# Retention sample path reworked: fp32 query-state product on four column tiles, zero-padded key blocks, shared normalise and gate helpers

A Trainium2 kernel in Tile, reviewed for correctness before it was run.

## The reference

~~~python
import jax, jax.numpy as jnp
from jax import lax
import numpy as np
D_MODEL = 1024
BATCH = 1
SEQ = 512
DEPTH = 2
DEC_BATCH = 8
DEC_SEQ = 8
PAST_LEN = 4096
PAGE_SIZE = 128
N_MIXERS = 2
N_RET_LAYERS = (DEPTH + 1) // 2
N_POOL_LAYERS = DEPTH // 2
RET_HEADS = 4
RET_DK = D_MODEL // RET_HEADS
RET_DV = 2 * D_MODEL // RET_HEADS
RET_CHUNK = 128
ROPE_BASE = 10000.0
POOL_WINDOWS = (2, 4, 8, 16)
POOL_GROUPS = len(POOL_WINDOWS)
POOL_GC = D_MODEL // POOL_GROUPS
POOL_BUF = max(POOL_WINDOWS) - 1
N_MEM = 256
X_HEADS = 4
X_HEAD_DIM = D_MODEL // X_HEADS
D_FF = 2816
CONV_W = 3
NORM_EPS = 1e-6
GN_EPS = 1e-5
kernel_name = 'retention_pool_hybrid_decode_step'
F32 = jnp.float32
def rmsnorm(x, g):
    xf = x.astype(F32)
    y = xf * lax.rsqrt(jnp.mean(xf * xf, axis=-1, keepdims=True) + NORM_EPS)
    return (y * g.astype(F32)).astype(x.dtype)
def rope(x, pos):
    d = x.shape[-1]
    inv = 1.0 / (ROPE_BASE ** (jnp.arange(0, d, 2, dtype=F32) / d))
    ang = pos[:, None] * inv[None, :]
    cos = jnp.cos(ang)[None, :, None, :]
    sin = jnp.sin(ang)[None, :, None, :]
    xf = x.astype(F32)
    x1, x2 = xf[..., : d // 2], xf[..., d // 2:]
    return jnp.concatenate([x1 * cos - x2 * sin, x2 * cos + x1 * sin], axis=-1)
def log_decay():
    return jnp.log(1.0 - 2.0 ** (-5.0 - jnp.arange(RET_HEADS, dtype=F32)))
def retention_chunks(q, k, v, s0, chunk):
    B, L, H, dk = q.shape
    dv = v.shape[-1]
    n = L // chunk
    lg = log_decay()
    idx = jnp.arange(chunk, dtype=F32)
    rel = idx[:, None] - idx[None, :]
    inner = jnp.where(rel[None] >= 0, jnp.exp(jnp.maximum(rel, 0.0)[None] * lg[:, None, None]), 0.0)
    q_dec = jnp.exp((idx + 1.0)[None, :] * lg[:, None])[..., None]
    k_dec = jnp.exp((chunk - 1.0 - idx)[None, :] * lg[:, None])[..., None]
    c_dec = jnp.exp(chunk * lg)[:, None, None]
    def blocks(t):
        return t.reshape(B, n, chunk, H, t.shape[-1]).transpose(1, 0, 3, 2, 4)
    def step(s, inp):
        qc, kc, vc = inp
        scores = jnp.einsum('bhqd,bhkd->bhqk', qc, kc) * inner
        o = jnp.einsum('bhqk,bhkv->bhqv', scores, vc) + jnp.einsum('bhqd,bhdv->bhqv', qc * q_dec, s)
        s = s * c_dec + jnp.einsum('bhkd,bhkv->bhdv', kc * k_dec, vc)
        return s, o
    s, o = lax.scan(step, s0, (blocks(q), blocks(k), blocks(v)))
    o = o.transpose(1, 0, 3, 2, 4).reshape(B, L, H, dv)
    return o, s
def retention_mixer(h, pos, s0, w_in, gn_g, w_out):
    B, L, _ = h.shape
    hk = RET_HEADS * RET_DK
    hv = RET_HEADS * RET_DV
    proj = h @ w_in
    q = rope(proj[..., :hk].reshape(B, L, RET_HEADS, RET_DK), pos)
    k = rope(proj[..., hk:2 * hk].reshape(B, L, RET_HEADS, RET_DK), pos) * (RET_DK ** -0.5)
    v = proj[..., 2 * hk:2 * hk + hv].reshape(B, L, RET_HEADS, RET_DV).astype(F32)
    g = proj[..., 2 * hk + hv:].astype(F32)
    chunk = min(RET_CHUNK, L)
    o, s = retention_chunks(q, k, v, s0.astype(F32), chunk)
    mu = jnp.mean(o, axis=-1, keepdims=True)
    var = jnp.mean(jnp.square(o - mu), axis=-1, keepdims=True)
    o = ((o - mu) * lax.rsqrt(var + GN_EPS)).reshape(B, L, hv) * gn_g.astype(F32)
    out = (jax.nn.silu(g) * o).astype(h.dtype) @ w_out
    return out, s
def pool_mixer(h, pos, buf, w_group, scale):
    B, L, D = h.shape
    P = POOL_BUF
    ext = jnp.concatenate([buf.astype(h.dtype), h], axis=1)
    ef = ext.astype(F32)
    cs = jnp.concatenate([jnp.zeros((B, 1, D), F32), jnp.cumsum(ef, axis=1)], axis=1)
    outs = []
    for gi, w in enumerate(POOL_WINDOWS):
        sl = slice(gi * POOL_GC, (gi + 1) * POOL_GC)
        win_sum = cs[:, P + 1:P + L + 1, sl] - cs[:, P + 1 - w:P + L + 1 - w, sl]
        cnt = jnp.minimum(pos + 1.0, float(w))
        outs.append(win_sum / cnt[None, :, None])
    pooled = jnp.concatenate(outs, axis=-1) - h.astype(F32)
    mixed = jnp.einsum('blgc,gcd->blgd', pooled.reshape(B, L, POOL_GROUPS, POOL_GC), w_group.astype(F32))
    out = mixed.reshape(B, L, D) * scale.astype(F32)
    return out.astype(h.dtype), ext[:, -P:]
def mem_kv(mem, g, wk, wv):
    B, M, _ = mem.shape
    hm = rmsnorm(mem, g)
    k = (hm @ wk).reshape(B, M, X_HEADS, X_HEAD_DIM)
    v = (hm @ wv).reshape(B, M, X_HEADS, X_HEAD_DIM)
    return k, v
def cross_attn(h, k, v, wq, wo):
    B, L, _ = h.shape
    q = (h @ wq).reshape(B, L, X_HEADS, X_HEAD_DIM)
    s = jnp.einsum('blhd,bmhd->bhlm', q.astype(F32), k.astype(F32)) * (X_HEAD_DIM ** -0.5)
    p = jax.nn.softmax(s, axis=-1)
    o = jnp.einsum('bhlm,bmhd->blhd', p, v.astype(F32)).reshape(B, L, D_MODEL)
    return o.astype(h.dtype) @ wo
def conv_ffn(h, buf, w_up, cw, cb, w_down):
    L = h.shape[1]
    u = h @ w_up
    ext = jnp.concatenate([buf.astype(u.dtype), u], axis=1)
    c = cb
    for j in range(CONV_W):
        c = c + cw[j] * ext[:, j:j + L]
    a, gate = c[..., :D_FF], c[..., D_FF:]
    y = (a * jax.nn.silu(gate)) @ w_down
    return y, ext[:, -(CONV_W - 1):]
def trunk(x, pos, ret_s0, pool_b0, conv_b0, mem_k, mem_v, w_ret_in, ret_gn, w_ret_out, pool_w, pool_scale,
          w_xq, w_xo, w_up, conv_w, conv_b, w_down, norm_mix, norm_xattn, norm_ffn, norm_final):
    new_ret, new_pool, new_conv = [], [], []
    for i in range(DEPTH):
        j = i // N_MIXERS
        h = rmsnorm(x, norm_mix[i])
        if i % N_MIXERS == 0:
            out, s = retention_mixer(h, pos, ret_s0[j], w_ret_in[j], ret_gn[j], w_ret_out[j])
            new_ret.append(s)
        else:
            out, b = pool_mixer(h, pos, pool_b0[j], pool_w[j], pool_scale[j])
            new_pool.append(b)
        x = x + out
        x = x + cross_attn(rmsnorm(x, norm_xattn[i]), mem_k[i], mem_v[i], w_xq[i], w_xo[i])
        y, cbuf = conv_ffn(rmsnorm(x, norm_ffn[i]), conv_b0[i], w_up[i], conv_w[i], conv_b[i], w_down[i])
        new_conv.append(cbuf)
        x = x + y
    return rmsnorm(x, norm_final), jnp.stack(new_ret), jnp.stack(new_pool), jnp.stack(new_conv)
def setup_inputs(seed: int = 0) -> dict:
    key = jax.random.key(seed)
    ks = jax.random.split(key, 32)
    nrm = lambda k, shape, s: jax.random.normal(k, shape, F32) * s
    hk = RET_HEADS * RET_DK
    hv = RET_HEADS * RET_DV
    return {
        'x_prompt': nrm(ks[0], (BATCH, SEQ, D_MODEL), 1.0),
        'x_sample': nrm(ks[1], (DEC_BATCH, DEC_SEQ, D_MODEL), 1.0),
        'mem_prompt': nrm(ks[2], (BATCH, N_MEM, D_MODEL), 1.0),
        'cache_mem_k': nrm(ks[3], (DEPTH, DEC_BATCH, N_MEM, X_HEADS, X_HEAD_DIM), 1.0),
        'cache_mem_v': nrm(ks[4], (DEPTH, DEC_BATCH, N_MEM, X_HEADS, X_HEAD_DIM), 1.0),
        'state_ret': nrm(ks[5], (N_RET_LAYERS, DEC_BATCH, RET_HEADS, RET_DK, RET_DV), 0.1),
        'cache_pool': nrm(ks[6], (N_POOL_LAYERS, DEC_BATCH, POOL_BUF, D_MODEL), 1.0),
        'cache_ffn_conv': nrm(ks[7], (DEPTH, DEC_BATCH, CONV_W - 1, 2 * D_FF), 1.0),
        'w_ret_in': nrm(ks[8], (N_RET_LAYERS, D_MODEL, 2 * hk + 2 * hv), D_MODEL ** -0.5),
        'ret_gn': 1.0 + nrm(ks[9], (N_RET_LAYERS, hv), 0.02),
        'w_ret_out': nrm(ks[10], (N_RET_LAYERS, hv, D_MODEL), hv ** -0.5),
        'pool_w': nrm(ks[11], (N_POOL_LAYERS, POOL_GROUPS, POOL_GC, POOL_GC), POOL_GC ** -0.5),
        'pool_scale': 1.0 + nrm(ks[12], (N_POOL_LAYERS, D_MODEL), 0.02),
        'norm_mem': 1.0 + nrm(ks[13], (DEPTH, D_MODEL), 0.02),
        'w_xq': nrm(ks[14], (DEPTH, D_MODEL, D_MODEL), D_MODEL ** -0.5),
        'w_xk': nrm(ks[15], (DEPTH, D_MODEL, D_MODEL), D_MODEL ** -0.5),
        'w_xv': nrm(ks[16], (DEPTH, D_MODEL, D_MODEL), D_MODEL ** -0.5),
        'w_xo': nrm(ks[17], (DEPTH, D_MODEL, D_MODEL), D_MODEL ** -0.5),
        'w_up': nrm(ks[18], (DEPTH, D_MODEL, 2 * D_FF), D_MODEL ** -0.5),
        'conv_w': nrm(ks[19], (DEPTH, CONV_W, 2 * D_FF), CONV_W ** -0.5),
        'conv_b': nrm(ks[20], (DEPTH, 2 * D_FF), 0.02),
        'w_down': nrm(ks[21], (DEPTH, D_FF, D_MODEL), D_FF ** -0.5),
        'norm_mix': 1.0 + nrm(ks[22], (DEPTH, D_MODEL), 0.02),
        'norm_xattn': 1.0 + nrm(ks[23], (DEPTH, D_MODEL), 0.02),
        'norm_ffn': 1.0 + nrm(ks[24], (DEPTH, D_MODEL), 0.02),
        'norm_final': 1.0 + nrm(ks[25], (D_MODEL,), 0.02),
    }
def reference(x_prompt, x_sample, mem_prompt, cache_mem_k, cache_mem_v, state_ret, cache_pool, cache_ffn_conv,
              w_ret_in, ret_gn, w_ret_out, pool_w, pool_scale, norm_mem, w_xq, w_xk, w_xv, w_xo,
              w_up, conv_w, conv_b, w_down, norm_mix, norm_xattn, norm_ffn, norm_final):
    B = x_prompt.shape[0]
    pos_p = jnp.arange(x_prompt.shape[1], dtype=F32)
    pos_s = PAST_LEN + jnp.arange(x_sample.shape[1], dtype=F32)
    kvs = [mem_kv(mem_prompt, norm_mem[i], w_xk[i], w_xv[i]) for i in range(DEPTH)]
    mem_k_p = jnp.stack([kv[0] for kv in kvs])
    mem_v_p = jnp.stack([kv[1] for kv in kvs])
    ret0 = jnp.zeros((N_RET_LAYERS, B, RET_HEADS, RET_DK, RET_DV), F32)
    pool0 = jnp.zeros((N_POOL_LAYERS, B, POOL_BUF, D_MODEL), x_prompt.dtype)
    conv0 = jnp.zeros((DEPTH, B, CONV_W - 1, 2 * D_FF), x_prompt.dtype)
    y_prompt, ret_p, pool_p, conv_p = trunk(
        x_prompt, pos_p, ret0, pool0, conv0, mem_k_p, mem_v_p, w_ret_in, ret_gn, w_ret_out, pool_w, pool_scale,
        w_xq, w_xo, w_up, conv_w, conv_b, w_down, norm_mix, norm_xattn, norm_ffn, norm_final)
    y_sample, ret_s, pool_s, conv_s = trunk(
        x_sample, pos_s, state_ret, cache_pool, cache_ffn_conv, cache_mem_k, cache_mem_v, w_ret_in, ret_gn,
        w_ret_out, pool_w, pool_scale, w_xq, w_xo, w_up, conv_w, conv_b, w_down, norm_mix, norm_xattn,
        norm_ffn, norm_final)
    return (y_prompt, y_sample, ret_p, ret_s.astype(state_ret.dtype), pool_p, pool_s, conv_p, conv_s, mem_k_p, mem_v_p)
_drawn_inputs = setup_inputs
def setup_inputs(seed=0):
    import zlib
    import numpy as np
    out = dict(_drawn_inputs(seed))
    spreads = {}
    factors = {'ret_gn': 4.584,
     'pool_scale': 13.235,
     'norm_mem': 2.781,
     'conv_b': 3.324,
     'norm_xattn': 8.0,
     'norm_final': 21.797,
     'norm_ffn': 2.732}
    for name, (base, spread) in spreads.items():
        noise = np.random.default_rng([zlib.crc32(name.encode()), seed]).standard_normal(out[name].shape)
        drawn = base * np.exp(spread * noise) if base else spread * noise
        out[name] = __import__('jax').numpy.asarray(drawn.astype(out[name].dtype))
    for name, factor in factors.items():
        out[name] = (out[name] * factor).astype(out[name].dtype)
    return out
~~~

## The kernel before

This version passed the check below.

Parts that the change does not touch are left out, as marked.

~~~python
from contextlib import ExitStack
import numpy as np
import concourse.bacc as bacc
import concourse.bass as bass
import concourse.tile as tile
from concourse import mybir
from concourse.bass_utils import run_bass_kernel_spmd
F32 = mybir.dt.float32
F32R = mybir.dt.float32r
AF = mybir.ActivationFunctionType
ALU = mybir.AluOpType
AX = mybir.AxisListType
PSUM = bass.MemoryType.PSUM
DRAM = bass.MemoryType.DRAM
D = 1024
L = 512
B = 8
T = 8
NS = B * T
NT = NS + L
NH = NT // 2
KT = D // 128
H = 4
DK = 256
DV = 512
XD = 256
NM = 256
DFF = 2816
NJ = DFF // 128
POOLW = (2, 4, 8, 16)
PB = 15
EPS = 1e-6
GN_EPS = 1e-5
EXT = 10 * B + 2 + L
PEXT = (PB + T) * B + PB + L
PS0 = (PB + T) * B
G_MIX, G_XA, G_FFN, G_MEM, G_FIN, G_GN, G_PS = 0, 16, 32, 48, 64, 72, 88
A0 = 224
def const_tables():
# ... lines 40 to 42 left out
    pos = np.concatenate([np.tile(4096 + np.arange(T, dtype=np.float32), B), np.arange(L, dtype=np.float32)])
# ... lines 44 to 110 left out
def body(ctx, tc, a, cdec):
# ... lines 112 to 116 left out
    def open_pool(stack, name, bufs=1, **kw):
        return stack.enter_context(tc.tile_pool(name=name, bufs=bufs, reuse_waits="tile", **kw))
# ... lines 119 to 127 left out
    def acc():
        return P.acc.tile([128, 1024], F32, tag="acc", name=nm("acc"))
    def tp():
        return P.tp.tile([128, 512], F32, tag="tp", name=nm("tp"))
    def new(p, shape, tag, dt=F32, **kw):
        return p.tile(shape, dt, tag=tag, name=nm(tag), **kw)
    def cols(ap):
# ... lines 135 to 137 left out
        return n
    def mm(out, lhsT, rhs, start, stop):
        i = nc.tensor.matmul(out, lhsT, rhs, start=start, stop=stop)
        if not wv.inside:
# ... lines 142 to 146 left out
    def mm3(out, lh, ll, rh, rl, start, stop):
        mm(out, lh, rh, start, False)
        mm(out, lh, rl, False, False)
        mm(out, ll, rh, False, stop)
    def split(hi, lo, src, scale=None, lo_pool=False):
        if scale is None:
            act.copy(hi, src)
# ... lines 154 to 168 left out
    class W:
        pool = first = None
        lo = 0
    def load_w(src, shape):
        raw = new(W.pool, shape, "wraw", bufs=W.raw_bufs)
        dma.dma_start(out=raw, in_=src)
# ... lines 175 to 177 left out
        return wh, wl
    def w_cols(w, r0, nk, c0):
        return load_w(w[r0:r0 + nk * 128, c0:c0 + 128].rearrange("(k p) c -> p k c", p=128), [128, nk, 128])
    def w_rows(w, r0, nk, c0, n):
        return load_w(w[r0:r0 + nk * 128, c0:c0 + n].rearrange("(k p) c -> p k c", p=128), [128, nk, n])
    HALF = ((A0, 0), (A0 + NH, NH))
# ... lines 184 to 192 left out
    class Task:
        def __init__(self, load, run, lead=False):
            self.load, self.run, self.lead = load, run, lead
    def run_tasks(tasks, then=None):
        w = W.first or tasks[0].load()
        W.first = None
        for i, t in enumerate(tasks):
# ... lines 200 to 204 left out
            w = nxt if last or nxt is not None else tasks[i + 1].load()
    def project(cols_, xk, evac, nk=KT, r0=0, lead=False):
        tasks = []
        def one(i):
# ... lines 209 to 232 left out
        return tasks + [one(k) for k in range(i, len(cols_))]
    def rstd_pow(out, ss, n, rows, p, scale, eps):
        v = new(p, [128, 8], "rp_v", bufs=2)
        dve.tensor_scalar(out=v[:rows, :n], in0=ss, scalar1=scale, scalar2=eps, op0=ALU.mult, op1=ALU.add)
# ... lines 237 to 239 left out
    def broadcast_rstd(rt, p):
# ... lines 241 to 249 left out
        for c in range(4):
            mm(ps[:, 128 * c:128 * c + 128], ones, dg[:, NS + 128 * c:NS + 128 * c + 128], True, True)
        act.copy(rstd_bc[:, NS:], ps)
    def tok_rstd(rt, sq, p):
        ps = tp()
        for c in range(5):
            o = chunk(c)[1]
            mm(ps[:, c:c + 1], sq[:, o:o + 128], ones[:, 0:1], True, True)
        rstd_pow(rt, ps[:, 0:5], 5, 128, p, 1.0 / D, EPS)
    xt = {}
    class Norm:
        def __init__(self, gcol=None):
            self.gcol, self.xhl, self.sq = gcol, None, None
        def square(self, kt):
            p, xk = xt["pool"], xt["x"][:, kt]
            if self.sq is None:
                self.sq = new(p, [128, NT], "sqacc")
                act.activation(self.sq, xk, AF.Square)
            else:
                t = new(p, [128, NT], "qt", bufs=2)
                act.activation(t, xk, AF.Square)
                dve.tensor_tensor(out=self.sq, in0=self.sq, in1=t, op=ALU.add)
        def split(self, kt):
            if self.xhl is None:
                self.xhl = new(gp, [128, 2, KT, NT], "xhl", F32R)
            split(self.xhl[:, 0, kt], self.xhl[:, 1, kt], xt["x"][:, kt], scale=gv[:, self.gcol + kt:self.gcol + kt + 1])
        def feed(self, kt):
            if self.gcol is not None:
                self.split(kt)
            self.square(kt)
        def xk(self, kt):
            return self.xhl[:, 0, kt], self.xhl[:, 1, kt]
        def rstd(self, wait):
            p = xt["pool"]
            yield wait
            rt = new(p, [128, 5], "rt_tok", bufs=2)
# ... lines 286 to 290 left out
    def add_x(norm=None):
        def evac(i, ps):
            x = xt["x"]
            dve.tensor_tensor(out=x[:, i], in0=x[:, i], in1=flat(ps), op=ALU.add)
            if norm is not None:
                norm.feed(i)
        return evac
    def mem_prep(l, p, st):
# ... lines 299 to 306 left out
        for kp in range(KT // 2):
            ps = tp()
            for j in range(2):
                for c in range(2):
                    transpose(ps[:, j * 256 + c * 128:j * 256 + c * 128 + 128],
                              mraw[c][:, (2 * kp + j) * 128:(2 * kp + j + 1) * 128], ident)
            for j in range(2):
                kt = 2 * kp + j
                split(mT[:, 0, kt], mT[:, 1, kt], ps[:, j * 256:(j + 1) * 256],
                      scale=gv[:, G_MEM + 8 * l + kt:G_MEM + 8 * l + kt + 1])
            yield 0.5
        for c in range(2):
# ... lines 319 to 322 left out
    def mem_tasks(l, p, st):
        tasks = []
        for w, (src, out) in enumerate((("w_xk", "o_mem_k"), ("w_xv", "o_mem_v"))):
            for nh in range(2):
                hold = {}
                for kp in range(4):
                    def run(wt, w=w, out=out, nh=nh, kp=kp, hold=hold):
                        if kp == 2 and "side" in st:
                            wv.join(st["side"])
                        mT = st["mT"]
# ... lines 333 to 343 left out
                        if kp == 3:
                            ev = new(p, [128, 2, 512], "m4k", bufs=3)
                            for c in range(2):
                                act.activation(ev[:, c], ps[:, c * 512:(c + 1) * 512], AF.Copy, scale=st["rm"][:, c:c + 1])
                            for dst in (a[out][l, 0].rearrange("m h d -> m (h d)"), kv_dram[l][w]):
                                dma.dma_start(out=dst[:, 512 * nh:512 * nh + 512].rearrange("(c p) d -> p c d", p=128),
                                              in_=ev)
                    tasks.append(Task(lambda src=src, kp=kp, nh=nh: w_rows(a[src][l], 256 * kp, 2, 512 * nh, 512), run))
        return tasks
    sR = ctx.enter_context(ExitStack())
# ... lines 354 to 356 left out
    sM = ExitStack()
    W.pool = open_pool(sM, "wM")
    W.raw_bufs, W.hl_bufs = 4, 3
    mp = open_pool(sM, "mp")
    pool.memset(ones, 1.0)
    pool.memset(mhalf, -0.5)
    st0 = {}
    prep0 = mem_prep(0, mp, st0)
    dma.dma_start(out=ident, in_=a["c_eye"])
    vec = new(mp, [96, 128], "vec")
    dma.dma_start(out=vec, in_=a["p_vec"])
    next(prep0)
    mtasks0 = mem_tasks(0, mp, st0)
    W.first = mtasks0[0].load()
    next(prep0)
    ps = tp()
    transpose(ps[:, 0:96], vec, ident[:96, :96])
    dve.tensor_copy(gv, ps[:, 0:96])
    next(prep0)
# ... lines 376 to 378 left out
    def prologue():
        xr = []
        ss = new(mp, [128, 5], "xss")
        for c in range(5):
            t = new(mp, [128, D], "xr", bufs=5)
            r, _ = chunk(c)
            src = a["x_sample"].rearrange("b t d -> (b t) d") if c == 0 else a["x_prompt"][0, 128 * (c - 1):128 * c]
            dma.dma_start(out=t[:r], in_=src)
            xr.append(t)
            if c < 4:
# ... lines 389 to 392 left out
        for kt in range(KT):
            transpose(ps[:, 64 * kt:64 * kt + 64], xr[0][:NS, kt * 128:(kt + 1) * 128], ident[:NS, :NS])
        psv = ps.rearrange("p (k t) -> p k t", k=KT)
        xg = new(mp, [128, KT, NS], "xg")
        dve.tensor_copy(xT[:, :, 0:NS], psv)
        dve.tensor_tensor(out=xg, in0=xT[:, :, 0:NS], in1=gv[:, G_MIX:G_MIX + KT].unsqueeze(2).to_broadcast([128, KT, NS]),
                          op=ALU.mult)
        split(xhl[:, 0, :, 0:NS], xhl[:, 1, :, 0:NS], xg)
        for kt in range(KT):
            yield 1.5
            ps = tp()
            for c in range(1, 5):
                transpose(ps[:, 128 * (c - 1):128 * c], xr[c][:, kt * 128:(kt + 1) * 128], ident)
            split(xhl[:, 0, kt, NS:], xhl[:, 1, kt, NS:], ps, scale=gv[:, G_MIX + kt:G_MIX + kt + 1])
            dve.tensor_copy(xT[:, kt, NS:], ps)
            dma.dma_start(out=x_dram[:, kt], in_=xT[:, kt])
        for c in range(5):
            r, _ = chunk(c)
            junk = new(mp, [128, D], "m4k", bufs=3)
            act.activation(junk[:r], xr[c][:r], AF.Square, accum_out=ss[:r, c:c + 1])
        rstd_pow(rtok[:NS, 0:1], ss[:NS, 0:1], 1, NS, mp, 1.0 / D, EPS)
        rstd_pow(rtok[:, 1:5], ss[:, 1:5], 4, 128, mp, 1.0 / D, EPS)
        yield 5.0
        yield from broadcast_rstd(rtok, mp)
    wv.spawn(prologue(), 2.0)
    def first_A():
        W.pool, W.raw_bufs, W.hl_bufs = wA, 2, 2
        return w_cols(a["w_ret_in"][0], 0, KT, 0)
    wv.run(run_tasks(mtasks0, first_A))
    wv.drain()
    sM.close()
    ap1 = open_pool(sR, "ap1", side="right")
    sA = ExitStack()
    ap = open_pool(sA, "ap")
    w_in, w_out = a["w_ret_in"][0], a["w_ret_out"][0]
    tab = new(ap, [128, 532], "tab")
    dma.dma_start(out=tab, in_=a["c_tab"][:, 0:532])
    cs = new(ap1, [128, 2, NT], "cs")
    dma.dma_start(out=cs, in_=a["c_rope"])
    for i in range(2):
        dve.tensor_tensor(out=cs[:, i], in0=cs[:, i], in1=rstd_bc, op=ALU.mult)
    sel_f = new(ap, [NS, 4, 128], "At", bufs=2)
    dma.dma_start(out=sel_f, in_=a["c_tab"][0:NS, 640:1152].rearrange("p (a b) -> p a b", a=4))
    sel = new(ap, [NS, 4, 128], "sel", F32R)
    act.copy(sel, sel_f)
    xs = new(ap1, [128, KT, 128], "xs", F32R)
    for hl in range(2):
        pool.tensor_copy(xs[:, :, 64 * hl:64 * hl + 64], f(xhl[:, hl, :, 0:NS]))
    Z = new(ap, [128, 2, 1088], "Z", F32R)
    pool.memset(f(Z), 0.0)
    Zv = Z.rearrange("p k (b s) -> p k b s", s=136)
    AOFF = (0, 512, 896, 1152)
    hd = [dict() for _ in range(H)]
    y3 = {}
    def rope_evac(i, ps, s):
        p = flat(ps)
        if i == 0:
            s["r"] = new(ap1, [128, 2, NT], "r")
            s["t"] = new(ap1, [128, NT], "rt", bufs=2)
            dve.tensor_tensor(out=s["t"], in0=p, in1=cs[:, 1], op=ALU.mult)
            dve.tensor_tensor(out=s["r"][:, 0], in0=p, in1=cs[:, 0], op=ALU.mult)
            return
        r, t = s["r"], new(ap1, [128, NT], "rt", bufs=2)
        dve.tensor_tensor(out=t, in0=p, in1=cs[:, 1], op=ALU.mult)
        dve.tensor_tensor(out=r[:, 1], in0=p, in1=cs[:, 0], op=ALU.mult)
        pool.tensor_tensor(out=r[:, 0], in0=r[:, 0], in1=t, op=ALU.subtract)
        pool.tensor_tensor(out=r[:, 1], in0=r[:, 1], in1=s["t"], op=ALU.add)
    def gn_stats(o, rows):
        st = new(ap, [128, 6], "gn_st", bufs=2)
        mv = new(ap, [128, 2], "gn_mv", bufs=3)
        rs = new(ap, [128, 1], "gn_rs", bufs=3)
        dve.bn_stats(st[:rows], o)
        dve.bn_aggr(mv[:rows], st[:rows])
        rstd_pow(rs[:rows], mv[:rows, 1:2], 1, rows, ap, 1.0, GN_EPS)
        return mv, rs
    def gate_out(h, on, rows, c0):
        ps = tp()
        sg = hd[h]["sg"]
        for i in range(4):
            transpose(ps[:, rows * i:rows * (i + 1)], on[:rows, 128 * i:128 * i + 128], ident[:rows, :rows])
        y = new(ap, [128, 4, 128], "yt", bufs=2)
        dve.tensor_tensor(out=y[:, :, :rows], in0=ps[:, :4 * rows].rearrange("p (i t) -> p i t", i=4),
                          in1=sg[:, :, c0:c0 + rows], op=ALU.mult)
        if h < 3:
            dma.dma_start(out=y_dram[:, 4 * h:4 * h + 4, c0:c0 + rows], in_=y[:, :, :rows])
        else:
            for i2 in range(2):
                t = y3[i2]
                split(t[:, 0, :, c0:c0 + rows], t[:, 1, :, c0:c0 + rows], y[:, 2 * i2:2 * i2 + 2, :rows])
    def keys_side(h):
        s = hd[h]
        r, khl, qhl = s["rk"], s["khl"], s["qhl"]
        yield 4.5
        ks = new(ap, [128, 2, 128], "ks", F32R)
        for hl in range(2):
            pool.tensor_copy(ks[:, :, 64 * hl:64 * hl + 64], f(khl[:, hl, :, 0:NS]))
        s["kt_s"] = kt_s = new(ap, [NS, 2, 256], "kt_s", F32R)
        ps = tp()
        for k2 in range(2):
            transpose(ps[:NS, 128 * k2:128 * k2 + 128], r[:, k2, 0:NS], ident)
        split(kt_s[:, 0], kt_s[:, 1], ps[:NS, 0:256], scale=tab[:NS, 528 + h:529 + h])
        yield 1.0
        s["kd"] = kd = new(ap1, [128, 2, 4, 256], "kdA", F32R)
        for c2 in range(2):
            ps = tp()
            for j in range(2):
                c = 2 * c2 + j
                for k2 in range(2):
                    transpose(ps[:, 256 * j + 128 * k2:256 * j + 128 * k2 + 128],
                              r[:, k2, NS + 128 * c:NS + 128 * c + 128], ident)
            for j in range(2):
                c = 2 * c2 + j
                split(kd[:, 0, c], kd[:, 1, c], ps[:, 256 * j:256 * j + 256],
                      scale=tab[:, 512 + 4 * h + c:512 + 4 * h + c + 1])
            yield 1.5
        ps = tp()
        for k2 in range(2):
            for hl in range(2):
                mm(ps[:, :NS], ks[:, k2], qhl[:, hl, k2, 0:NS], k2 + hl == 0, k2 + hl == 2)
        t1 = new(ap, [NS, NS], "sc1", bufs=2)
        act.copy(t1, ps[64:128, :NS])
        dve.tensor_tensor(out=t1, in0=ps[0:64, :NS], in1=t1, op=ALU.add)
        dve.tensor_tensor(out=t1, in0=t1, in1=tab[:NS, 256 + 64 * h:320 + 64 * h], op=ALU.mult)
        s["As"] = As = new(ap, [NS, 128], "As", F32R)
        split(As[:, 0:64], As[:, 64:128], t1)
    def mid_side(h):
        s = hd[h]
        kd, vhl, vs, kt_s, khl, qhl = s["kd"], s["vhl"], s["vs"], s["kt_s"], s["khl"], s["qhl"]
        yield 1.5
        for k2 in range(2):
            ps = tp()
            for c in range(4):
                cc = slice(128 * k2, 128 * k2 + 128)
                mm3(ps, kd[:, 0, c, cc], kd[:, 1, c, cc], vhl[:, 0, c], vhl[:, 1, c], c == 0, c == 3)
                yield 0.0
            sp = new(ap, [128, DV], "S", bufs=7)
            act.copy(sp, ps)
            dma.dma_start(out=a["o_ret_p"][0, 0, h, 128 * k2:128 * k2 + 128], in_=sp)
        s["kst"] = kst = new(ap, [128, 2, 256], "kst", F32R)
        s["vst"] = vst = new(ap, [128, 2, DV], "vst", F32R)
        for w, (src, dst, n) in enumerate(((kt_s, kst, 256), (vs, vst, DV))):
            for j in range(2):
                ps = tp()
                rr = slice(32 * j, 32 * j + 32)
                for hl in range(2):
                    mm(ps[:, :n], sel[rr, 2 * w + hl], src[rr, hl], hl == 0, hl == 1)
                act.copy(dst[:, j], ps[:, :n])
            yield 0.5
        s["bl"] = wv.spawn(b_side(h), 0.5)
        s["A"] = A = new(ap1, [128, 2, 1280], "kdA", F32R)
        for kc in range(4):
            n = L - 128 * kc
            ps = tp()
            for k2 in range(2):
                c0 = NS + 128 * kc
                mm3(ps[:, :n], khl[:, 0, k2, c0:c0 + 128], khl[:, 1, k2, c0:c0 + 128], qhl[:, 0, k2, c0:NT],
                    qhl[:, 1, k2, c0:NT], k2 == 0, k2 == 1)
            t2 = new(ap, [128, 512], "At", bufs=2)
            dve.tensor_tensor(out=t2[:, :n], in0=ps[:, :n], in1=s["dt"][:, :n], op=ALU.mult)
            split(A[:, 0, AOFF[kc]:AOFF[kc] + n], A[:, 1, AOFF[kc]:AOFF[kc] + n], t2[:, :n], lo_pool=True)
            yield 1.0
    def b_side(h):
        s = hd[h]
        As, vs, kst, vst = s["As"], s["vs"], s["kst"], s["vst"]
        S, hl_ = {}, {}
        def state(t, u):
            return t[0, u // 2, h, 128 * (u % 2):128 * (u % 2) + 128]
        def load(u):
            if u < 2 * B:
                S[u] = new(ap, [128, DV], "S", bufs=7)
                dma.dma_start(out=S[u], in_=state(a["state_ret"], u))
        def prep(u):
            if u < 2 * B:
                hl_[u] = [new(ap, [128, DV], t, F32R, bufs=3) for t in ("Sh", "Sl")]
                split(*hl_[u], S[u], lo_pool=True)
        for u in range(7 - 1):
            load(u)
        yield 3.5
        prep(0)
        yield 1.0
        prep(1)
        pso = tp()
        for hl in range(2):
            mm(pso, As, vs[:, hl], hl == 0, False)
        yield 0.3
        for u in range(2 * B):
            load(u + 7 - 1)
            prep(u + 2)
            b, k2 = divmod(u, 2)
            g, j = b % 4, b // 4
            psu = tp()
            mm(psu, kst[32 * g:32 * g + 32, j, 128 * k2:128 * k2 + 128], vst[32 * g:32 * g + 32, j], True, True)
            for i, t in enumerate(hl_.pop(u)):
                mm(pso, Z[:, k2, 128 * b:128 * b + 128], t, False, u == 2 * B - 1 and i == 1)
            Su = S.pop(u)
            dve.scalar_tensor_tensor(out=Su, in0=Su, scalar=cdec[h], in1=psu, op0=ALU.mult, op1=ALU.add)
            dma.dma_start(out=state(a["o_ret_s"], u), in_=Su)
            yield 1.9
        t0 = new(ap, [NS, DV], "At", bufs=2)
        act.copy(t0, pso[64:128])
        dve.tensor_tensor(out=t0, in0=pso[0:64], in1=t0, op=ALU.add)
        mv, rs = gn_stats(t0, NS)
        dve.tensor_scalar(out=t0, in0=t0, scalar1=mv[:NS, 0:1], scalar2=rs[:NS], op0=ALU.subtract, op1=ALU.mult)
        yield 5.5
        gate_out(h, t0, NS, 0)
    def out_side(h):
        s = hd[h]
        A, vhl = s["A"], s["vhl"]
        ons = {}
        for qc in range(5):
            if qc < 4:
                ps = tp()
                for kc in range(qc + 1):
                    o = AOFF[kc] + 128 * (qc - kc)
                    mm3(ps, A[:, 0, o:o + 128], A[:, 1, o:o + 128], vhl[:, 0, kc], vhl[:, 1, kc], kc == 0, kc == qc)
                mv, rs = gn_stats(ps, 128)
                ons[qc] = on = new(ap, [128, 512], "on", bufs=2)
                nb = new(ap, [128, 1], "gn_nb", bufs=3)
                dve.tensor_scalar(out=nb, in0=mv[:, 0:1], scalar1=rs, scalar2=-1.0, op0=ALU.mult, op1=ALU.mult)
                act.activation(on, ps, AF.Identity, scale=rs, bias=nb)
                yield 6.0
            if qc > 0:
                gate_out(h, ons.pop(qc - 1), 128, NS + 128 * (qc - 1))
                yield 0.5
    def xk0(kt):
        return xhl[:, 0, kt], xhl[:, 1, kt]
    yk = {}
    def y_load(ft, hi, lo):
        yr = new(ap1, [128, NT], "yr", bufs=2)
        dma.dma_start(out=yr, in_=y_dram[:, ft])
        split(hi, lo, yr)
        yk[ft] = hi, lo
    def y2_side():
        yield 3.0
        for ft, tag in ((8, "xs"), (9, "cs"), (10, "r")):
            t = new(ap1, [128, 2, NT], tag, F32R)
            y_load(ft, t[:, 0], t[:, 1])
            yield 1.5
        y_load(11, *(new(ap1, [128, NT], "rt", F32R, bufs=2) for _ in range(2)))
    def head_tasks(h):
        s = hd[h]
        sq_, sk_ = {}, {}
        def ev_q(i, ps):
            if i == 0 and h > 0:
                wv.join(hd[h - 1]["mid"])
            rope_evac(i, ps, sq_)
            if i == 1:
                s["dt"] = dt = new(ap, [128, 512], "dt")
                dma.dma_start(out=dt, in_=a["c_dtab"][:, h])
                s["qhl"] = qhl = new(ap1, [128, 2, 2, NT], "qhl", F32R)
                split(qhl[:, 0], qhl[:, 1], sq_["r"])
                s["tq"] = tq = new(ap, [128, 2, NS], "tq")
                for k2 in range(2):
                    dve.tensor_tensor(out=tq[:, k2], in0=sq_["r"][:, k2, 0:NS], in1=tab[:, 64 * h:64 * h + 64], op=ALU.mult)
        def ev_k(i, ps):
            rope_evac(i, ps, sk_)
            if i == 1:
                s["rk"] = sk_["r"]
                s["khl"] = khl = new(ap1, [128, 2, 2, NT], "khl", F32R)
                split(khl[:, 0], khl[:, 1], sk_["r"])
                if h > 0:
                    wv.join(hd[h - 1]["bl"], hd[h - 1]["out"])
                split(Zv[:, :, :, 0:8], Zv[:, :, :, 64:72], s["tq"].rearrange("p k (b t) -> p k b t", t=T))
                s["keys"] = wv.spawn(keys_side(h))
        tasks = project([(w_in, 256 * h), (w_in, 256 * h + 128)], xk0, ev_q)
        tasks += project([(w_in, D + 256 * h), (w_in, D + 256 * h + 128)], xk0, ev_k)
        for kp in range(4):
            def run(wt, kp=kp):
                wh, wl = wt
                if kp == 0:
                    s["pv"] = [acc(), acc()]
                    s["pvs"] = tp()
                pv, pvs = s["pv"], s["pvs"]
                def one(c, j):
                    kt = 2 * kp + j
                    cs_ = slice(NS + 128 * c, NS + 128 * c + 128)
                    mm3(pv[c // 2][:, 512 * (c % 2):512 * (c % 2) + 512], xhl[:, 0, kt, cs_], xhl[:, 1, kt, cs_],
                        wh[:, j], wl[:, j], kt == 0, kt == KT - 1)
                for c in range(4):
                    for j in range(2):
                        one(c, j)
                        yield
                for j in range(2):
                    kt = 2 * kp + j
                    mm(pvs, xs[:, kt], wh[:, j], kt == 0, False)
                    mm(pvs, xs[:, kt], wl[:, j], False, kt == KT - 1)
                yield
                if kp < 3:
                    return
                wv.join(s["keys"])
                s["vhl"] = vhl = new(ap1, [128, 2, 4, DV], "vhl", F32R)
                s["vs"] = vs = new(ap, [NS, 2, DV], "vs", F32R)
                for c in range(4):
                    split(vhl[:, 0, c], vhl[:, 1, c], pv[c // 2][:, 512 * (c % 2):512 * (c % 2) + 512],
                          scale=rtok[:, c + 1:c + 2])
                t0 = new(ap, [NS, DV], "At", bufs=2)
                act.copy(t0, pvs[64:128])
                dve.tensor_tensor(out=t0, in0=pvs[0:64], in1=t0, op=ALU.add)
                split(vs[:, 0], vs[:, 1], t0, scale=rtok[:NS, 0:1])
                s["mid"] = wv.spawn(mid_side(h), 1.5)
                if h == 3:
                    s["y2"] = wv.spawn(y2_side())
            tasks.append(Task(lambda kp=kp: w_rows(w_in, 256 * kp, 2, 2 * D + DV * h, 512), run))
        def ev_g(i, ps):
            if i == 0:
                s["sg"] = new(ap, [128, 4, NT], "sg")
            sg = s["sg"]
            dve.tensor_tensor(out=sg[:, i], in0=flat(ps), in1=rstd_bc, op=ALU.mult)
            act.activation(sg[:, i], sg[:, i], AF.Silu)
            act.activation(sg[:, i], sg[:, i], AF.Copy, scale=gv[:, G_GN + 4 * h + i:G_GN + 4 * h + i + 1])
            if i == 3:
                wv.join(s["mid"])
                if h == 3:
                    for i2, tag in enumerate(("qhl", "khl")):
                        y3[i2] = new(ap1, [128, 2, 2, NT], tag, F32R)
                s["out"] = wv.spawn(out_side(h))
        return tasks + project([(w_in, 4 * D + DV * h + 128 * i) for i in range(4)], xk0, ev_g)
    def out_tasks():
        tasks = []
        evac = add_x(first_norm)
        for grp in range(4):
            hold = {}
            for part, k0 in enumerate((8, 0, 4, 12)):
                def run(wt, part=part, k0=k0, grp=grp, hold=hold):
                    if part == 0:
                        if grp == 0:
                            wv.join(hd[3]["y2"])
                        hold.update({0: acc(), 1: acc()})
                    if grp == 0 and part == 1:
                        ya = new(gp, [128, 2, KT, NT], "xhl", F32R)
                        for ft in range(8):
                            y_load(ft, ya[:, 0, ft], ya[:, 1, ft])
                    if grp == 0 and part == 3:
                        wv.join(hd[3]["out"], hd[3]["bl"])
                        for i in range(4):
                            yk[12 + i] = y3[i // 2][:, 0, i % 2], y3[i // 2][:, 1, i % 2]
                        sA.close()
                        xt["pool"] = xp = open_pool(sX, "xp")
                        xt["x"] = new(xp, [128, KT, NT], "x")
                        for kt in range(KT):
                            dma.dma_start(out=xt["x"][:, kt], in_=x_dram[:, kt])
                        W.pool = open_pool(sX, "wB")
                        W.raw_bufs, W.hl_bufs = 3, 3
                    wh, wl = wt
                    if grp == 3 and part == 3:
                        first_norm.gcol = G_XA
                        for kt in range(4):
                            first_norm.split(kt)
                    for m, kt in [(m, kt) for kt in range(4) for m in range(2)] if part < 3 else \
                            [(m, kt) for m in range(2) for kt in range(4)]:
                        cc = slice(128 * m, 128 * m + 128)
                        mm_kt(hold[m], (wh[:, :, cc], wl[:, :, cc]), kt, *yk[k0 + kt], part + kt == 0,
                              part == 3 and kt == 3)
                        yield
                        if part == 3 and kt == 3:
                            evac(2 * grp + m, hold[m])
                            if grp == 3 and m == 0:
                                first_norm.split(4)
                                first_norm.split(5)
                tasks.append(Task(lambda k0=k0, grp=grp: w_rows(w_out, 128 * k0, 4, 256 * grp, 256), run))
        return tasks
# ... lines 754 to 763 left out
    def cross(l, norm, nnext):
        with ExitStack() as sp, ExitStack() as s:
            psum_pools(sp, f"psX{l}", 2, 4)
            p = open_pool(s, f"xa{l}")
            rside = norm.finish()
            qo = new(p, [128, 2, KT, NT], "qo", F32R)
            Zt = []
            for hp in range(2):
                Zt.append(new(p, [128, 4, 288], f"Z{hp}"))
                pool.memset(Zt[hp], 0.0)
            def zview(hp, k):
                return Zt[hp][:, k].rearrange("p (i r) -> p i r", r=72)[:, :, 0:64].rearrange(
# ... lines 776 to 781 left out
            cv = a["cache_mem_v"][l].rearrange("b m h d -> b m (h d)")
            def load_kv(src, h, tag="kvp", bufs=4):
                t = new(p, [128, 2, 256], tag, bufs=bufs)
                dma.dma_start(out=t, in_=src[:, 256 * h:256 * h + 256].rearrange("(c p) d -> p c d", p=128))
                return t
            def turned(kr):
                ps = tp()
                for k2 in range(2):
                    for c in range(2):
                        transpose(ps[:, 256 * k2 + 128 * c:256 * k2 + 128 * c + 128],
                                  kr[:, c, 128 * k2:128 * k2 + 128], ident)
                return ps.rearrange("p (k m) -> p k m", k=2)
            def hl(src, tag):
                t = [new(p, [128, 2, 256], tag + x, F32R) for x in "hl"]
                split(*t, src)
                return t
            def softmax(sc, n=2):
# ... lines 799 to 803 left out
                for i in range(n):
                    act.activation(pr[:, i], sc[:, i], AF.Exp, scale=1.0 / 16.0, bias=mx[:, i:i + 1],
                                   accum_out=sm[:, i:i + 1])
                dve.reciprocal(sm[:, :n], sm[:, :n])
# ... lines 808 to 810 left out
            def prompt_side(h):
                kr, vr = load_kv(kv_dram[l][0], h), load_kv(kv_dram[l][1], h)
                yield 3.0
                kh, kl = hl(turned(kr), "p")
                vh, vl = hl(vr, "pv")
                yield 2.5
                prs = []
# ... lines 818 to 826 left out
                for half in range(2):
# ... lines 828 to 830 left out
                    for c2 in range(2):
                        for mc in range(2):
                            transpose(ps[:, 256 * mc + 128 * c2:256 * mc + 128 * c2 + 128],
                                      prs[half][:, c2, 128 * mc:128 * mc + 128], ident)
                    split(pT[:, 0], pT[:, 1], ps.rearrange("p (m t) -> p m t", m=2))
                    yield 2.5
                    ps = tp()
                    for k2 in range(2):
                        for mc in range(2):
                            cc = slice(128 * k2, 128 * k2 + 128)
                            mm3(ps[:, 256 * k2:256 * k2 + 256], vh[:, mc, cc], vl[:, mc, cc], pT[:, 0, mc], pT[:, 1, mc],
                                mc == 0, mc == 1)
                    t0 = NS + 256 * half
                    split(qo[:, 0, 2 * h:2 * h + 2, t0:t0 + 256], qo[:, 1, 2 * h:2 * h + 2, t0:t0 + 256],
                          ps.rearrange("p (k t) -> p k t", k=2))
            def stacked(hp, src, prep, ahead, pace):
                tl, q = {}, []
                def load(n):
                    if n < 2 * B:
                        tl[n] = load_kv(src[n // 2], 2 * hp + n % 2, "kvr", 9)
                for n in range(4):
                    load(n)
                yield 3.0
                ps = tp()
                for n in range(2 * B + ahead):
                    load(n + 4)
                    if n < 2 * B:
                        q.append(prep(tl.pop(n), n))
                    m = n - ahead
                    if m >= 0 and m % 4 == 3:
                        i, four = m // 4, q[:4]
                        del q[:4]
                        for j2 in range(2):
                            for j, w in enumerate(four):
                                s_, hh = divmod(j, 2)
                                c = 64 * i + 32 * s_
                                mm(ps[32 * j:32 * j + 32, 0:256], Zt[hp][:, 2 * hh + j2, c:c + 32], w[:, j2],
                                   i + j2 == 0, i == 3 and j2 == 1)
                    yield pace
                return ps
            def key_T(kr, n):
                kt = new(p, [128, 2, 256], "kT", bufs=6)
                (dve.tensor_copy if n % 3 == 2 else act.copy)(kt, turned(kr))
                return kt
            def sample_side(hp):
                while hp and hp - 1 not in at:
                    yield 1.0
                ps = yield from stacked(hp, ck, key_T, 2, 0.7)
# ... lines 879 to 881 left out
                for mc in range(2):
                    transpose(pt[:, 128 * mc:128 * mc + 128], pr[:, 0, 128 * mc:128 * mc + 128], ident)
                for mc in range(2):
                    for hh in range(2):
# ... lines 886 to 924 left out
            def wo_tasks(hp, before, norm=None):
                k0 = 4 * hp
                evac = add_x(norm)
                def load(c):
                    return w_rows(a["w_xo"][l], 128 * k0, 4, 256 * c, 256)
                def lead(ws):
# ... lines 931 to 1147 left out
    PART = ((0, NS + 256, (0, 1, 2)), (NS + 256, 256, (3, 4)))
    def final_tasks(p, w_down, j0, n, st):
        fs = {}
        def rows_side(hv, m, g):
# ... lines 1152 to 1163 left out
            for c in (c for c in chunks if c):
                ev = dve.tensor_copy if c % 2 else act.copy
                ev(y[:, c, cc], ps[:, k0 + 128 * (c % 2):k0 + 128 * (c % 2) + 128])
        def norm_side(hv, sq, last, rows):
            c0, _, chunks = PART[hv]
            yield 2.5
# ... lines 1170 to 1235 left out
_INS = [
# ... lines 1237 to 1240 left out
_OUTS = [
# ... lines 1242 to 1250 left out
def kernel(**inputs):
# ... lines 1252 to 1259 left out
    for name, v in arrays.items():
        aps[name[3:]] = nc.dram_tensor(name, v.shape, mybir.dt.from_np(v.dtype), kind="ExternalInput").ap()
    for name, shape in _OUTS:
        aps[name] = nc.dram_tensor(name, shape, F32, kind="ExternalOutput").ap()
# ... lines 1264 to 1268 left out
~~~

## The change

The decode rows of each retention head stop splitting every loaded state tile into a high and a low F32R part. The query-times-state product runs directly in fp32 on four 32-column tiles, with batch `4g+j` placed at PSUM rows `32j+8g`. The state update uses a key tensor that is zero outside its batch's 32 rows, so it can contract over all 128 partitions. Group norm and gating of the sample rows then use the same 128-row code as the prompt, and `gate_out` gathers the sample columns back into token order.

~~~diff
--- before.py
+++ after.py
@@ -437,14 +437,18 @@
     act.copy(sel, sel_f)
     xs = new(ap1, [128, KT, 128], "xs", F32R)
     for hl in range(2):
         pool.tensor_copy(xs[:, :, 64 * hl:64 * hl + 64], f(xhl[:, hl, :, 0:NS]))
-    Z = new(ap, [128, 2, 1088], "Z", F32R)
-    pool.memset(f(Z), 0.0)
-    Zv = Z.rearrange("p k (b s) -> p k b s", s=136)
+    Z = new(ap, [128, 2, 272], "Z")
+    pool.memset(Z, 0.0)
+    Zv = Z.rearrange("p k (g r) -> p k g r", r=136)[:, :, :, 0:128].rearrange("p k g (j s) -> p k g j s", s=32)[:, :, :, :, 0:T]
+    kst = new(ap, [128, B, 256], "kst", F32R)
+    pool.memset(f(kst), 0.0)
     AOFF = (0, 512, 896, 1152)
     hd = [dict() for _ in range(H)]
     y3 = {}
+    As = new(ap, [NS, 128], "As")
+    pool.memset(As, 0.0)
     def rope_evac(i, ps, s):
         p = flat(ps)
         if i == 0:
             s["r"] = new(ap1, [128, 2, NT], "r")
@@ -464,22 +468,37 @@
         dve.bn_stats(st[:rows], o)
         dve.bn_aggr(mv[:rows], st[:rows])
         rstd_pow(rs[:rows], mv[:rows, 1:2], 1, rows, ap, 1.0, GN_EPS)
         return mv, rs
-    def gate_out(h, on, rows, c0):
+    def gate_out(h, on, c0):
         ps = tp()
         sg = hd[h]["sg"]
         for i in range(4):
-            transpose(ps[:, rows * i:rows * (i + 1)], on[:rows, 128 * i:128 * i + 128], ident[:rows, :rows])
+            transpose(ps[:, 128 * i:128 * (i + 1)], on[:, 128 * i:128 * i + 128], ident)
         y = new(ap, [128, 4, 128], "yt", bufs=2)
-        dve.tensor_tensor(out=y[:, :, :rows], in0=ps[:, :4 * rows].rearrange("p (i t) -> p i t", i=4),
-                          in1=sg[:, :, c0:c0 + rows], op=ALU.mult)
+        psv = ps.rearrange("p (i t) -> p i t", i=4)
+        n = 128
+        if c0:
+            dve.tensor_tensor(out=y, in0=psv, in1=sg[:, :, c0:c0 + n], op=ALU.mult)
+        else:
+            n = NS
+            for g in range(2):
+                dve.tensor_tensor(out=y[:, :, 32 * g:32 * g + 32].rearrange("p i (j t) -> p i j t", t=T),
+                                  in0=psv.rearrange("p i (j s) -> p i j s", s=32)[:, :, :, 8 * g:8 * g + T],
+                                  in1=sg[:, :, 32 * g:32 * g + 32].rearrange("p i (j t) -> p i j t", t=T), op=ALU.mult)
         if h < 3:
-            dma.dma_start(out=y_dram[:, 4 * h:4 * h + 4, c0:c0 + rows], in_=y[:, :, :rows])
+            dma.dma_start(out=y_dram[:, 4 * h:4 * h + 4, c0:c0 + n], in_=y[:, :, :n])
         else:
             for i2 in range(2):
                 t = y3[i2]
-                split(t[:, 0, :, c0:c0 + rows], t[:, 1, :, c0:c0 + rows], y[:, 2 * i2:2 * i2 + 2, :rows])
+                split(t[:, 0, :, c0:c0 + n], t[:, 1, :, c0:c0 + n], y[:, 2 * i2:2 * i2 + 2, :n])
+    def normed(o):
+        mv, rs = gn_stats(o, 128)
+        on = new(ap, [128, 512], "on", bufs=2)
+        nb = new(ap, [128, 1], "gn_nb", bufs=3)
+        dve.tensor_scalar(out=nb, in0=mv[:, 0:1], scalar1=rs, scalar2=-1.0, op0=ALU.mult, op1=ALU.mult)
+        act.activation(on, o, AF.Identity, scale=rs, bias=nb)
+        return on
     def keys_side(h):
         s = hd[h]
         r, khl, qhl = s["rk"], s["khl"], s["qhl"]
         yield 4.5
@@ -512,10 +531,10 @@
         t1 = new(ap, [NS, NS], "sc1", bufs=2)
         act.copy(t1, ps[64:128, :NS])
         dve.tensor_tensor(out=t1, in0=ps[0:64, :NS], in1=t1, op=ALU.add)
         dve.tensor_tensor(out=t1, in0=t1, in1=tab[:NS, 256 + 64 * h:320 + 64 * h], op=ALU.mult)
-        s["As"] = As = new(ap, [NS, 128], "As", F32R)
-        split(As[:, 0:64], As[:, 64:128], t1)
+        pool.tensor_copy(As.rearrange("p (j s) -> p j s", s=32)[:, :, 0:16].rearrange("p j (g t) -> p g j t", t=T),
+                         t1.rearrange("p (g j t) -> p g j t", g=2, t=T))
     def mid_side(h):
         s = hd[h]
         kd, vhl, vs, kt_s, khl, qhl = s["kd"], s["vhl"], s["vs"], s["kt_s"], s["khl"], s["qhl"]
         yield 1.5
@@ -524,20 +543,23 @@
             for c in range(4):
                 cc = slice(128 * k2, 128 * k2 + 128)
                 mm3(ps, kd[:, 0, c, cc], kd[:, 1, c, cc], vhl[:, 0, c], vhl[:, 1, c], c == 0, c == 3)
                 yield 0.0
-            sp = new(ap, [128, DV], "S", bufs=7)
+            sp = new(ap, [128, DV], "S", bufs=10)
             act.copy(sp, ps)
             dma.dma_start(out=a["o_ret_p"][0, 0, h, 128 * k2:128 * k2 + 128], in_=sp)
-        s["kst"] = kst = new(ap, [128, 2, 256], "kst", F32R)
         s["vst"] = vst = new(ap, [128, 2, DV], "vst", F32R)
-        for w, (src, dst, n) in enumerate(((kt_s, kst, 256), (vs, vst, DV))):
+        for w, (src, n) in enumerate(((kt_s, 256), (vs, DV))):
             for j in range(2):
                 ps = tp()
                 rr = slice(32 * j, 32 * j + 32)
                 for hl in range(2):
                     mm(ps[:, :n], sel[rr, 2 * w + hl], src[rr, hl], hl == 0, hl == 1)
-                act.copy(dst[:, j], ps[:, :n])
+                if w:
+                    act.copy(vst[:, j], ps[:, :n])
+                    continue
+                for g in range(4):
+                    act.copy(kst[32 * g:32 * g + 32, 4 * j + g], ps[32 * g:32 * g + 32, :n])
             yield 0.5
         s["bl"] = wv.spawn(b_side(h), 0.5)
         s["A"] = A = new(ap1, [128, 2, 1280], "kdA", F32R)
         for kc in range(4):
@@ -552,50 +574,40 @@
             split(A[:, 0, AOFF[kc]:AOFF[kc] + n], A[:, 1, AOFF[kc]:AOFF[kc] + n], t2[:, :n], lo_pool=True)
             yield 1.0
     def b_side(h):
         s = hd[h]
-        As, vs, kst, vst = s["As"], s["vs"], s["kst"], s["vst"]
-        S, hl_ = {}, {}
+        vst = s["vst"]
+        S = {}
+        order = [(4 * g + j, k2) for g in range(2) for k2 in range(2) for j in range(4)]
         def state(t, u):
-            return t[0, u // 2, h, 128 * (u % 2):128 * (u % 2) + 128]
+            b, k2 = order[u]
+            return t[0, b, h, 128 * k2:128 * k2 + 128]
         def load(u):
             if u < 2 * B:
-                S[u] = new(ap, [128, DV], "S", bufs=7)
+                S[u] = new(ap, [128, DV], "S", bufs=10)
                 dma.dma_start(out=S[u], in_=state(a["state_ret"], u))
-        def prep(u):
-            if u < 2 * B:
-                hl_[u] = [new(ap, [128, DV], t, F32R, bufs=3) for t in ("Sh", "Sl")]
-                split(*hl_[u], S[u], lo_pool=True)
-        for u in range(7 - 1):
+        for u in range(8):
             load(u)
-        yield 3.5
-        prep(0)
-        yield 1.0
-        prep(1)
+        yield 4.5
         pso = tp()
-        for hl in range(2):
-            mm(pso, As, vs[:, hl], hl == 0, False)
+        mm(pso, As, s["vs32"], True, False)
         yield 0.3
         for u in range(2 * B):
-            load(u + 7 - 1)
-            prep(u + 2)
-            b, k2 = divmod(u, 2)
-            g, j = b % 4, b // 4
+            b, k2 = order[u]
+            if u % 4 == 0:
+                for j in range(4):
+                    c = 128 * (b // 4) + 32 * j
+                    mm(pso[32 * j:32 * j + 32], Z[:, k2, c:c + 32], S[u + j], False, u == 2 * B - 4)
             psu = tp()
-            mm(psu, kst[32 * g:32 * g + 32, j, 128 * k2:128 * k2 + 128], vst[32 * g:32 * g + 32, j], True, True)
-            for i, t in enumerate(hl_.pop(u)):
-                mm(pso, Z[:, k2, 128 * b:128 * b + 128], t, False, u == 2 * B - 1 and i == 1)
+            mm(psu, kst[:, b, 128 * k2:128 * k2 + 128], vst[:, b // 4], True, True)
             Su = S.pop(u)
             dve.scalar_tensor_tensor(out=Su, in0=Su, scalar=cdec[h], in1=psu, op0=ALU.mult, op1=ALU.add)
             dma.dma_start(out=state(a["o_ret_s"], u), in_=Su)
-            yield 1.9
-        t0 = new(ap, [NS, DV], "At", bufs=2)
-        act.copy(t0, pso[64:128])
-        dve.tensor_tensor(out=t0, in0=pso[0:64], in1=t0, op=ALU.add)
-        mv, rs = gn_stats(t0, NS)
-        dve.tensor_scalar(out=t0, in0=t0, scalar1=mv[:NS, 0:1], scalar2=rs[:NS], op0=ALU.subtract, op1=ALU.mult)
-        yield 5.5
-        gate_out(h, t0, NS, 0)
+            load(u + 8)
+            yield 1.7
+        on = normed(pso)
+        yield 6.0
+        gate_out(h, on, 0)
     def out_side(h):
         s = hd[h]
         A, vhl = s["A"], s["vhl"]
         ons = {}
@@ -604,16 +616,12 @@
                 ps = tp()
                 for kc in range(qc + 1):
                     o = AOFF[kc] + 128 * (qc - kc)
                     mm3(ps, A[:, 0, o:o + 128], A[:, 1, o:o + 128], vhl[:, 0, kc], vhl[:, 1, kc], kc == 0, kc == qc)
-                mv, rs = gn_stats(ps, 128)
-                ons[qc] = on = new(ap, [128, 512], "on", bufs=2)
-                nb = new(ap, [128, 1], "gn_nb", bufs=3)
-                dve.tensor_scalar(out=nb, in0=mv[:, 0:1], scalar1=rs, scalar2=-1.0, op0=ALU.mult, op1=ALU.mult)
-                act.activation(on, ps, AF.Identity, scale=rs, bias=nb)
+                ons[qc] = normed(ps)
                 yield 6.0
             if qc > 0:
-                gate_out(h, ons.pop(qc - 1), 128, NS + 128 * (qc - 1))
+                gate_out(h, ons.pop(qc - 1), NS + 128 * (qc - 1))
                 yield 0.5
     def xk0(kt):
         return xhl[:, 0, kt], xhl[:, 1, kt]
     yk = {}
@@ -651,9 +659,10 @@
                 s["khl"] = khl = new(ap1, [128, 2, 2, NT], "khl", F32R)
                 split(khl[:, 0], khl[:, 1], sk_["r"])
                 if h > 0:
                     wv.join(hd[h - 1]["bl"], hd[h - 1]["out"])
-                split(Zv[:, :, :, 0:8], Zv[:, :, :, 64:72], s["tq"].rearrange("p k (b t) -> p k b t", t=T))
+                for k2 in range(2):
+                    pool.tensor_copy(Zv[:, k2], s["tq"][:, k2].rearrange("p (g j t) -> p g j t", g=2, t=T))
                 s["keys"] = wv.spawn(keys_side(h))
         tasks = project([(w_in, 256 * h), (w_in, 256 * h + 128)], xk0, ev_q)
         tasks += project([(w_in, D + 256 * h), (w_in, D + 256 * h + 128)], xk0, ev_k)
         for kp in range(4):
@@ -687,9 +696,11 @@
                           scale=rtok[:, c + 1:c + 2])
                 t0 = new(ap, [NS, DV], "At", bufs=2)
                 act.copy(t0, pvs[64:128])
                 dve.tensor_tensor(out=t0, in0=pvs[0:64], in1=t0, op=ALU.add)
-                split(vs[:, 0], vs[:, 1], t0, scale=rtok[:NS, 0:1])
+                s["vs32"] = vs32 = new(ap, [NS, DV], "vs32")
+                act.activation(vs32, t0, AF.Copy, scale=rtok[:NS, 0:1])
+                split(vs[:, 0], vs[:, 1], vs32)
                 s["mid"] = wv.spawn(mid_side(h), 1.5)
                 if h == 3:
                     s["y2"] = wv.spawn(y2_side())
             tasks.append(Task(lambda kp=kp: w_rows(w_in, 256 * kp, 2, 2 * D + DV * h, 512), run))
~~~

## The check

The check is the build for the chip, then a run in the instruction-level simulator with its race detector on. The run must end, and the outputs must be finite and agree with the reference within bounds. The ways it can end:

A. it passes
B. a data race: two accesses to the same memory (SBUF, PSUM or DRAM) that nothing orders, a PSUM bank conflict among them
C. a semaphore race: a wait that different increments can meet, or an increment or clear that is not ordered with a wait and can change what the wait sees
D. deadlock or hang: instructions wait on each other for ever, whether the build finds the cycle, the simulator stops, or the run times out
E. NaN or inf turns up in an output or on the way
F. wrong values: finite, but they differ from the reference by more than the check allows
G. a read of memory that was never written or still holds another tile's data, or an access out of bounds
H. the build refuses the kernel: no space, an operand or instruction that the hardware rules do not allow, or a check of the builder such as low-precision accumulation
I. the chip stops the program with an error

## The review, before the run

**Row layout.** `Zv` addresses column `136g+32j+t`, and the matmul reads `c = 128 * (b // 4) + 32 * j`, 32 columns wide. For g=0 the data sits at local columns 0..7, and for g=1 at 8..15. The last window is 224..255 of 272. `As` is written at `32j+8g+t` from query column `(4g+j)*8+t`, which is the same placement. `gate_out` reads `32j+8g+t` and writes y column `32g+8j+t`, which is token order. The three agree.

**State order.** `order[u]` gives u = 8g+4k2+j. At u = 0, 4, 8, 12 the matmuls use `S[u + j]`, which is batch 4g+j with the current k2. The loads, stores, `kst[:, b, ...]` and `vst[:, b // 4]` all take b and k2 from the same table.

**Padded keys.** The copies fill `kst[32*g:32*g+32, 4*j+g]`, so index b holds data only in quadrant b%4. The other rows keep the one memset, because every head rewrites the same region. All 128 rows of `vst` are written, so the padding contributes zero times a finite value. Memset through `f(...)` on an F32R tile was already done for the old `Z`.

**PSUM `pso`.** `mm(pso, As, s["vs32"], True, False)` writes all 128 partitions and 512 columns, so every written-bit is set before the column-tile matmuls accumulate. By the Trainium skill's PSUM page, clearing goes by bank and quadrant, and no later matmul in this bank starts a group. All four quadrants get their stop at u = 12. An fp32 matmul into `ps[32*j:32*j+32]` already exists in `stacked`; the new one has 512 columns, which is exactly one bank.

**Unused rows.** Rows `32j+16..32j+31` are exactly zero. Variance 0 plus 1e-5 gives a finite rstd, and `nb` is 0. No NaN arises, and the columns are dropped after the transpose.

**`S` slots.** Two `sp` tiles and eight loads make 10. `load(u + 8)` comes after the store of u, so tile 8 reuses `sp` 0, tile 9 reuses `sp` 1 and tile 10 reuses S0. Every release needed comes earlier in the code. The four reads at u%4==0 precede the in-place updates, and Tile orders that write after read.

**Persistent tiles.** `Z`, `As`, `kst` and the single-slot `vs32` are rewritten for head h+1 only after `wv.join(hd[h - 1]["bl"], hd[h - 1]["out"])` in `ev_k`. Tile tracks the accesses in any case.

**Least trusted: tag `on`, bufs=2.** `out_side` holds one tile across a yield while it makes the next, and `b_side` now takes a third. A likely order is on0, on1, gate 0, on2, on_b, gate 1, on3, gate b. Here on_b must wait for gate 1, which comes later in the code. Gate 1 needs on1, a `tp` bank and a `yt` slot, and depends on nothing from on_b.

The blocked work can hold `pso` and one prompt `tp` bank. It also holds at most two of the three `gn_rs` and `gn_nb` slots. `cross` uses four `tp` banks; the count for this phase is not shown, but four is likely here too. Ready work may pass a blocked write, so the chain drains. on3 likewise waits only for gate b or gate 2.

**Gate timing.** The sample gate needs `sg` and, for h = 3, `y3`. The `b_side` yields shrink from 40.7 to 38.0 units. If the units are microseconds of main PE work at one column per cycle, four G columns of 8·3·576 matmul columns take about 23. The gate falls near 42, well after the last `ev_g`.

**Space.** The affected tags go from 37,888 to 33,408 bytes per partition.

**Operands.** New access patterns have at most three free dims, as the old `Zv` split had. `pool` touches only SBUF. fp32 pairs with fp32, and F32R with F32R. No caller in the shown code keeps the old `gate_out` signature.

**Numerics.** The fp32 products replace split products and should not be less exact. The update keeps its three-term selection.

Chances: A 84%, B 1%, C 1%, D 6%, E 1%, F 3%, G 2%, H 2%, I 0%.

Forecast: A

## The result

The version passed the check. It also gave the right result on a Trainium2 chip.

## Why

**Row placement.** Three places must agree on the PSUM row of batch 4g+j, token t, and they do.

- The query data sits at column `136g+32j+t`, because `Zv` splits `Z` with `r=136`. The matmul window starts at `c = 128 * (b // 4) + 32 * j`. The data is therefore at local columns 0..7 for g=0 and 8..15 for g=1, and the rest of each window is memset zero.
- `As` takes its columns through `[:, :, 0:16]` and `(g t)`, which gives `32j+8g+t`.
- `gate_out` reads `8 * g:8 * g + T` in each group of 32 and writes column `32g+8j+t`.

A row stride of 128 in `Zv`, with `Z` 256 columns wide, would have put batches 4 to 7 on the rows of batches 0 to 3, giving finite but wrong values (not run).

**Accumulation in `pso`.** `mm(pso, As, s["vs32"], True, False)` covers all 128 partitions and the full 512 columns, and it precedes the sixteen column-tile matmuls, four at each of four trips, on the same engine. Those pass `False` for start, so each adds. A start flag on them would have cleared the bits of their quadrant and lost the `As` term (not run).

**Zero padding.** `kst` is allocated once and cleared by `pool.memset(f(kst), 0.0)`. Every head writes the same regions, `kst[32 * g:32 * g + 32, 4 * j + g]`, so the other rows stay zero. All of `vst` is written, so each padded product is zero times a finite number. A fresh `kst` per head with no memset would have fed unwritten or stale rows to a 128-row contraction (not run).

**State order and slots.** Load, store, `kst[:, b, ...]` and `vst[:, b // 4]` all take b and k2 from `order`. At trips u = 0, 4, 8 and 12 the matmuls read `S[u + j]` before `scalar_tensor_tensor` updates those tiles in place, and Tile orders the write after the read. `load(u + 8)` follows the store of u, so after each trip `S` holds at most eight state tiles. Before the first trip the eight loaded tiles and the two `sp` tiles make the ten slots of `bufs=10`.

**Reuse across heads.** `Z`, `As`, `kst` and `vs32` are rewritten for the next head only after `wv.join(hd[h - 1]["bl"], hd[h - 1]["out"])`. Tile tracks the accesses as well.

**Unused rows.** Rows `32j+16` to `32j+31` are exactly zero. `GN_EPS` keeps their rstd finite, and `gate_out` never picks their columns.

**Slots of `on`.** If the two coroutines meet, one possible code order is: on1 is written, gate 0 frees the slot of on0, on2 takes it, then comes the tile of `b_side`, then gate 1, which reads on1. The tile of `b_side` would wait for the slot of on1. Gate 1 stands later in the code but needs nothing from that tile, so it can go ahead and free the slot. The build found no deadlock.

**What is not settled.** No line shown joins the sample gate to the last `ev_g`. The gate needs all of `sg` and, for h = 3, `y3`. In the code shown, only the pacing of the yields puts it later, and the code of the weaver `wv` is left out. The pass shows that this pacing sufficed for this build, not by what margin. The exact meeting of the coroutines over `on`, and the number of `tp` banks in this phase, are also not shown.

## On a chip

A simulator pass leaves open whether real PSUM treats the written-bits as modelled. The Trainium skill's PSUM page says that on trn2 they behave as one bit per 32-partition quadrant and fp32 column, and here the full 128-row first matmul gives the same sums under that rule or a per-element one. The chip run gave the right result, which agrees with this; no timing was shown.

## The review in hindsight

The forecast was right. The deciding step was "Row layout", which worked out the column of `Zv`, the 32-wide window, the placement of `As` and the gather in `gate_out` with numbers and found that "The three agree". The check of the `pso` flags and of the padding of `kst` closed two other ways to wrong values or NaN.

The place named least trustworthy, the tag `on`, was argued soundly: the later reader does not depend on the waiting tile.

One weak step remains. "The gate falls near 42, well after the last `ev_g`" rests on the guess that yield units are microseconds. No join in the code shown stands behind it, and the run confirms only the outcome. The bank count "four is likely here too" is likewise a guess, though the review says so.

## What to carry to other kernels

When a change packs rows into a new layout, write the index formula at every producer and consumer and compare them with numbers for the first and the last group. When a contraction is widened over zero padding, find the memset, check that later trips write only the same regions, and check that the other operand is finite everywhere. When several matmuls add into parts of one PSUM bank, check that in every quadrant a start comes first, and that no later matmul in that bank and quadrant sets start again while the sum is open.
